# A change to a kernel

A Trainium2 kernel in raw Bass. Each change is traced through the code before it is run; then its result is given, and at the end why.

## The inputs

From the reference program:

~~~python
D_MODEL = 1024
BATCH = 1
SEQ = 256
DEPTH = 2
HEAD_DIM = 64
ROPE_THETA = 10000.0
RMS_EPS = 1e-6
N_BRANCH = 3
A_HEADS = 6
A_WIDTH = A_HEADS * HEAD_DIM
A_BLOCK = 256
A_TOPK = 3
A_QCHUNK = 32
B_HEADS = 6
B_WIDTH = B_HEADS * HEAD_DIM
B_KV_DIM = HEAD_DIM
B_TOPK = 256
B_IDX_HEADS = 4
B_IDX_DIM = HEAD_DIM
B_QCHUNK = 128
C_GROUPS = ((128, 1), (512, 4), (2048, 16))
C_SLOTS = 4
C_HEADS = C_SLOTS * len(C_GROUPS)
C_WIDTH = C_SLOTS * HEAD_DIM
C_BLOCK = 128
IN_SPLITS = (A_WIDTH, A_WIDTH, A_WIDTH, A_WIDTH,
             B_WIDTH, B_KV_DIM, B_KV_DIM, B_WIDTH, B_IDX_HEADS * B_IDX_DIM, B_IDX_DIM, B_IDX_HEADS,
             C_HEADS * HEAD_DIM, C_HEADS * HEAD_DIM, C_HEADS * HEAD_DIM, C_WIDTH,
             N_BRANCH * D_MODEL)
IN_WIDTH = sum(IN_SPLITS)
IN_OFFSETS = tuple(int(o) for o in np.cumsum(IN_SPLITS)[:-1])
CTX_LEN = 256
GRID_W = 64
N_MIXERS = 2
FFN_DIM = 2816
N_FOURIER_GROUPS = 4
FOURIER_GROUP_DIM = D_MODEL // N_FOURIER_GROUPS
N_MOD = 9
def setup_inputs(seed=0):
    out = dict(first_inputs(seed))
    for name, value in second_inputs(seed + 1).items():
        if name != "x":
            out[name + "_2"] = value
    return out
def setup_inputs(seed=0):
    import zlib
    import numpy as np
    out = dict(_drawn_inputs(seed))
    spreads = {}
    factors = {'norm_g': 3.55,
     'final_norm_g': 2.718,
     'ada_b_2': 3.807,
     'norm_g_2': 5.257,
     'final_g_2': 7.962,
     'four_b_2': 55.212}
    for name, (base, spread) in spreads.items():
        noise = np.random.default_rng([zlib.crc32(name.encode()), seed]).standard_normal(out[name].shape)
        drawn = base * np.exp(spread * noise) if base else spread * noise
        out[name] = jnp.asarray(drawn.astype(out[name].dtype))
    for name, factor in factors.items():
        out[name] = (out[name] * factor).astype(out[name].dtype)
    return out
~~~

## The kernel

This version passes the check below. Parts that the changes do not touch are left out, as marked.

~~~python
from contextlib import ExitStack, contextmanager
import numpy as np
import concourse.bass as bass
from concourse import mybir
F32 = mybir.dt.float32
F32R = mybir.dt.float32r
F16 = mybir.dt.float16
BF16 = mybir.dt.bfloat16
ACT = mybir.ActivationFunctionType
ALU = mybir.AluOpType
AX_X = mybir.AxisListType.X
P = 128
D = 1024
KT = D // P
T = 256
TT = T // P
HD = 64
LAYERS = 2
# ... lines 19 to 21 left out
TOPK = 64
FFN = 2816
FT = FFN // P
RING = 4
AHEAD = 3
VG, VW = 3, 408
DOWN = (6, 5, 6, 5)
W8 = (KT * P,) * RING
WV = (2 * VW,) * RING
WD = tuple(k * P for k in DOWN)
CW = KT * P
RH = 4
RDV = 512
ADA = 9 * KT
QK, VN, GATE, MIXG, BR, OUT = 24, 12, 8, 24, 8, 8
PER_LAYER = QK + VN + GATE + MIXG + BR + OUT
PER_D = QK + VN + BR + OUT
PER_A = GATE + MIXG
# ... lines 40 to 49 left out
        for qt in range(TT):
            units.append((qt, [(place(AQ + h), place(AK + h), "tri")], [64 * h], 64 * h))
    for s in range(4):
        for qt in (1, 0):
# ... lines 54 to 58 left out
        for qt in range(TT):
# ... lines 60 to 62 left out
UNITS = softmax_units()
NU = len(UNITS)
# ... lines 65 to 71 stand in the diff
class Tally:
    def __init__(self, start=0):
        self.base, self.n = 0, start
# ... lines 75 to 78 left out
    def now(self):
        return self.base + self.n
@contextmanager
def turns(eng, count, *tallies):
    kept = [(t, t.base, t.n) for t, _ in tallies]
    with eng.Fori(0, count) as i:
        for t, k in tallies:
            t.base = t.base + i * k
        yield i
# ... lines 88 to 94 stand in the diff
        def at(name, shape, dt, offset):
            return nc.alloc_sbuf_tensor_at(name, shape, dt, offset=offset)
# ... lines 97 to 101 left out
        def keep(name, shape, dt=F32):
            t = at(name, shape, dt, top[0])
            top[0] += size(shape, dt)
            return t
        x_at = top[0]
        x = keep("x", [P, 2, KT, T])
        hh = keep("h_high", [P, KT, 2 * T], F32R)
        sg = at("sg", [P, KT, 2 * T], F32, top[0])
# ... lines 110 to 113 left out
        cols = keep("cols", [P, NCOLS])
# ... lines 115 to 117 left out
        mask = keep("mask", [P, MASKW], BF16)
        rope = keep("rope", [P, 2, T])
# ... lines 120 to 126 stand in the diff
        sT = at("sT", [P, 4, T], F32, top[0])
        tn = keep("tn", [P, 2, 2 * T])
# ... lines 129 to 137 left out
        spare = keep("spare", [P, 8])
# ... lines 139 to 146 left out
        a1 = Area(arena)
        rot = a1("rot", [P, QK, T])
        mg = at("mg", [P, 3 * KT, T], F32, arena)
        heads = a1("heads", [P, NPOS // 2 + 1, T])
        vn = a1("vn", [P, TT, VG * VW])
        relu = at("relu", [P, 2, 2 * T], F32, a1.at)
        prob = [a1("prob0", [P, 768]), a1("prob1", [P, 384])]
        idx = at("idx", [P, TT, T], F32, a1.at)
# ... lines 155 to 163 stand in the diff
        a3 = Area(arena)
# ... lines 165 to 177 left out
        for a in (a1, a2, a3, a4):
            assert a.at <= nc.sbuf_top, (a.at, nc.sbuf_top)
        ps = ctx.enter_context(nc.psum_tensor("ps", [P, 8, 512], F32))
# ... lines 181 to 188 stand in the diff
        heads_in = sem("heads_in")
# ... lines 190 to 195 stand in the diff
        lo_done = sem("lo_done")
        chunk_done = sem("chunk_done")
        emptied_d = sem("emptied_d")
        emptied_a = sem("emptied_a")
# ... lines 200 to 207 left out
        act_split = sem("act_split")
# ... lines 209 to 235 left out
        dve_step = sem("dve_step")
# ... lines 237 to 240 left out
        def flat(t, k, lo=None, n=None):
            v = t[:, bass.ds(k, 1), :] if lo is None else t[:, bass.ds(k, 1), lo:lo + n]
            return v.rearrange("p a t -> p (a t)")
        MIX_CHUNK = [3 * (u // 4) + u % 4 if u % 4 < 3 else None for u in range(NU)]
        assert max(c for c in MIX_CHUNK if c is not None) == MIXG - 1
# ... lines 246 to 256 left out
        later = {}
# ... lines 258 to 264 left out
        def xk(k, halves):
# ... lines 266 to 272 stand in the diff
        block = ctx.enter_context(nc.Block())
# ... lines 274 to 284 stand in the diff
                        at_ = sum(widths[0:j]) if widths is WD else 0
                        row = i if widths is WD else RING * i + j
# ... lines 287 to 315 stand in the diff
            load(later["rq"][0], 64, W8, w2_d, KT)
            ffn(3)
            e.wait_ge(normed, 8 * (LAYERS + 1 + 2 * 3 + 1))
# ... lines 319 to 321 left out
        def _(e):
            n_sq, n_scaled, n_normed, n_split = Tally(), Tally(), Tally(), Tally()
# ... lines 324 to 330 stand in the diff
                lap0 = hybrid_lap(m0)
# ... lines 332 to 377 left out
            def col(name, k):
                return cols[:, bass.ds(COLS[name][0] + k, 1)]
            def mod_gains(lj, l, mrow, halves):
                def get(k):
                    return [(gain[:, lj, bass.ds(k, 1), q], mod[:, bass.ds(l * ADA + mrow * KT + k, 1), q])
                            for q in range(halves)]
                return get
# ... lines 385 to 394 stand in the diff
            per = ((n_sq, KT), (n_scaled, KT), (n_normed, KT), (n_split, 2 * KT + KT),
                   (n_relu, TT), (n_exp, NU), (n_copy, NU))
            with turns(e, LAYERS, *per) as L:
# ... lines 398 to 402 left out
                phase(laps("qk"), W8, WV)
                m0 = laps("vn")[0]
                for c in range(AHEAD, VN + AHEAD):
                    split(lap_of[0] + c // RING, m0 + c, c, WV[0] if c < VN else CW)
                    if c == 2 * AHEAD:
# ... lines 408 to 413 left out
                        for jq, half in ((2, 1), (3, 0)):
                            for r in range(2):
                                dst = 64 * half + 32 * r
                                e.dma_start(heads[dst:dst + 32, NPOS // 2, :],
                                            rot[32 * jq:32 * jq + 32, QK - 2 + r, :]).then_inc(heads_in, 16)
                for qt in range(TT):
                    w = P * (qt + 1)
                    e.wait_ge(logits, n_relu())
                    if qt:
                        e.wait_ge(idx_summed, n_relu.now - 1)
# ... lines 424 to 436 stand in the diff
                    e.wait_ge(maxed, n_exp())
                    if u >= 2:
                        e.wait_ge(turned, n_exp.now - 2)
                    e.activation(prob[u % 2][:, 0:w], score_slot(u)[:, 0:w], ACT.Exp, bias=nmax[:, u:u + 1],
                                 scale=HD ** -0.5, accum_out=rsum[:, u:u + 1]).then_inc(exped, 1)
                m0 = laps("mixg")[0]
                exp(0)
                for u in range(NU):
                    c = MIX_CHUNK[u]
                    if c is not None:
                        split(lap_of[0] + (c + AHEAD) // RING, m0 + c + AHEAD, c + AHEAD, CW)
# ... lines 448 to 456 stand in the diff
                        e.wait_ge(weighed, n_copy.now - 2)
                    e.activation(probT[u % 2][:, 0:w], ps[:, 3:5, :].rearrange("p a t -> p (a t)")[:, 0:w],
                                 ACT.Copy).then_inc(copied, 1)
                phase(laps("br"), W8, W8)
# ... lines 461 to 464 left out
            def ffn(f, l, jn, halves, made, width_after):
                norm(halves * T, mod_gains(3 * l + jn, l, 3 * jn, halves), to_hn, True, made)
                base = later[f"up{f}"]
# ... lines 468 to 474 stand in the diff
                phase(base, W8, WD, silu)
# ... lines 476 to 484 left out
            norm(2 * T, mod_gains(4, 1, 3, 2), to_hn, True, after(later["down2"], RING, RING * KT))
            phase(later["rq"], W8, W8)
# ... lines 487 to 493 stand in the diff
            for h in range(RH):
                if h:
                    e.wait_ge(rs_out, 4 * h)
                for b in range(2):
                    e.activation(dec[:, b, :, :], dist[:, b, :, :], ACT.Exp,
                                 scale=lg[:, RH * b + h:RH * b + h + 1]).then_inc(decayed, 1)
# ... lines 500 to 507 left out
        def _(e):
            n_hi, n_nhi = Tally(), Tally()
            e.memset(eps[:, :], EPS).then_inc(eps_set, 1)
# ... lines 511 to 517 stand in the diff
                                wh[:, c % RING, 0:width].bitcast(F32), ALU.subtract).then_inc(lo_done, 1)
            def phase(base, widths, after, extra=None, n_own=()):
# ... lines 520 to 579 left out
        def _(e):
            step = Tally()
            n_std, n_scaled, n_normed, n_nhi, n_nsplit = Tally(), Tally(), Tally(), Tally(), Tally()
            def norm(cols_n, split):
# ... lines 584 to 604 left out
                if split:
                    n_nsplit(KT)
# ... lines 607 to 614 stand in the diff
                e.tensor_tensor(tn[:, 1, 0:T], ps1, sn, ALU.mult).then_inc(dve_step, 1)
                e.tensor_tensor(tn[:, 1, T:2 * T], ps2, cs, ALU.mult).then_inc(dve_step, 1)
                own(4)
# ... lines 618 to 646 stand in the diff
                            last.then_inc(dve_step, 1)
                            step()
                    last.then_inc(emptied_d, 4)
                e.wait_ge(emptied_d, 4 + d0 + VN)
                e.tensor_scalar(iw[:, :, :], vn[:, :, 1216:1220], 1.0 / 16, None, ALU.mult).then_inc(dve_step, 1)
                own(1)
                for qt in range(TT):
# ... lines 654 to 658 left out
                    for h in range(1, 4):
                        last = e.scalar_tensor_tensor(out=acc, in0=relu[:, h % 2, w * (h // 2):w * (h // 2) + w], scalar=iw[:, qt, h:h + 1],
                                                      in1=acc, op0=ALU.mult, op1=ALU.add)
                        if h < 3:
                            last.then_inc(dve_step, 1)
                            own(1)
                    last.then_inc(idx_summed, 1)
                    e.wait_ge(idx_summed, n_relu.now)
# ... lines 667 to 673 stand in the diff
                        e.sem_inc(passed, 1)
# ... lines 675 to 677 left out
                    e.tensor_scalar(pk, acc, TAKEN / 2, NEG, ALU.is_gt, ALU.mult).then_inc(dve_step, 1)
                    own(1)
                    e.tensor_tensor(pk[:, w - P:w], pk[:, w - P:w], tri, ALU.add).then_inc(dve_step, 1)
# ... lines 681 to 688 left out
                def finish(u):
                    qt, _, _, yc = UNITS[u]
# ... lines 691 to 695 left out
                a0 = of_layer("mixg", L)[2]
                maximum(0)
# ... lines 698 to 703 stand in the diff
                            e.wait_ge(emptied_a, 4 + a0 + c + 1)
                            e.tensor_scalar(mg[:, c, :], mg[:, c, :], 1.0, None, ALU.add).then_inc(dve_step, 1)
                            own(1)
                            e.reciprocal(mg[:, c, :], mg[:, c, :])
                        finish(u - 1)
                finish(NU - 1)
                for f in range(KT):
                    e.wait_ge(yT_done, n_yT())
                    e.wait_ge(norm_split, n_nsplit.now + f + 1)
                    e.tensor_tensor(hn[:, f % 2, 0:T], ps[:, f % 4, 0:T], sg[:, f, T:2 * T], ALU.mult).then_inc(dve_step, 1)
                    own(1)
                    e.tensor_copy(hh[:, f, T:2 * T], hn[:, f % 2, 0:T]).then_inc(norm_hi, 1)
# ... lines 716 to 746 stand in the diff
                    for q in range(2):
# ... lines 748 to 753 left out
                        e.tensor_scalar(gate[:, 3 * l + jn, :, q], mod[:, c0 + 2 * KT:c0 + 3 * KT, q],
                                        1.0 if jn == 1 else 0.5, None, ALU.mult).then_inc(dve_step, 1)
# ... lines 756 to 758 left out
            e.scalar_tensor_tensor(out=lg[:, :], in0=cols[:, dc:dc + 8], scalar=-1.0, in1=cols[:, dc:dc + 8],
                                   op0=ALU.mult, op1=ALU.min).then_inc(mod_ready, 1)
            norm(T, False)
            e.wait_ge(context_in, 16)
            n_act = Tally()
            def ffn(f, l, jn, halves):
                norm(halves * T, True)
                w = halves * T
# ... lines 767 to 775 stand in the diff
                        e.tensor_copy(flat(ah, 2 * i + j, 0, w), hn[:, j, 0:w]).then_inc(act_hi, 1)
# ... lines 777 to 783 stand in the diff
                                out=xs, in0=ps[:, j, T * q:T * q + T],
                                scalar=gate[:, 3 * l + jn, bass.ds(2 * i + j, 1), q], in1=xs,
                                op0=ALU.mult, op1=ALU.add)
                            if q < halves - 1:
                                last.then_inc(dve_step, 1)
                                step()
                        last.then_inc(emptied_d, RING)
# ... lines 791 to 798 left out
            for n in range(16):
                b, f = divmod(n, 8)
                e.wait_ge(f2_done, n + 1)
                dst = hh[:, f, T * b:T * b + T]
                e.tensor_copy(dst, ps[:, 4 + n % 4, 0:T]).then_inc(dve_step, 1)
# ... lines 804 to 806 left out
            m0, d0, _, _ = later["four"]
            fb = COLS["four_b"][0]
# ... lines 809 to 815 stand in the diff
                                        cols[:, bass.ds(fb + o, 1)], gate[:, 1, bass.ds(o, 1), q], ALU.add, ALU.mult)\
# ... lines 817 to 819 left out
                    e.tensor_tensor(xs, xs, both(tn[:, 0, :], 2), ALU.add).then_inc(emptied_d, 1)
# ... lines 821 to 825 left out
            for name, dst in (("rq", qT), ("rk", kT)):
# ... lines 827 to 833 stand in the diff
                                e.tensor_copy(flat(kT, RING * i + j + b, T, T), ps[:, j + b, T:2 * T])\
                                    .then_inc(dve_step, 1)
                                step()
                        rotate(ps[:, j, 0:T], ps[:, j + 1, 0:T], rope2[:, 0, :], rope2[:, 1, :],
# ... lines 838 to 844 stand in the diff
                        last.then_inc(dve_step, 1)
                        step()
                last.then_inc(emptied_d, 4)
            for h in range(RH):
# ... lines 849 to 875 left out
                for dv in range(4):
# ... lines 877 to 879 left out
                    e.tensor_tensor(yr[:, dv, :], yr[:, dv, :], sgr[:, f, :], ALU.mult).then_inc(dve_step, 1)
                    own(1)
                    dst = hh[:, f // 2, T * (f % 2):T * (f % 2) + T]
                    e.tensor_copy(dst, yr[:, dv, :]).then_inc(dve_step, 1)
# ... lines 884 to 886 left out
                e.wait_ge(rgn, 4 * h + 4)
# ... lines 888 to 894 stand in the diff
            e.wait_ge(emptied_d, 4 + d0 + 2 * KT)
# ... lines 896 to 898 left out
        def _(e):
# ... lines 900 to 907 left out
            def products(bank, j, tiles, k0, move, lo, n, first, last):
                mh, ml = move
                for t in tiles:
# ... lines 911 to 914 left out
                    e.matmul(ps[:, bank, 0:n], wh[:, j, w], low, start=False, stop=False)
                    end = e.matmul(ps[:, bank, 0:n], wl[:, j, w], hi, start=False,
# ... lines 917 to 929 stand in the diff
                    for j in range(RING):
# ... lines 931 to 938 stand in the diff
                    for t in range(2):
# ... lines 940 to 943 left out
                        e.matmul(out, hh[:, k, tok], wh[:, j, w], start=(first and t == 0), stop=False)
# ... lines 945 to 958 stand in the diff
                        e.wait_ge(lo_done, RING + m0 + 4 * g + c + 1)
                        if g == 2 and c == 0:
                            e.wait_ge(emptied_d, 4 + d0 + 4)
                        natural(c, c, VW, 4 + 2 * (g % 2), TT, c == 0, c == 3).then_inc(chunk_done, 1)
# ... lines 963 to 966 left out
                for qt in range(TT):
                    w = P * (qt + 1)
                    e.wait_ge(emptied_d, 4 + d0 + 4 * (qt + 2))
                    for ih in range(4):
                        pos = IQ + ih
                        key = (24, 0) if pos % 2 == 0 else (23, 1)
                        lo = w * (ih // 2)
# ... lines 974 to 987 stand in the diff
                    w = P * (qt + 1)
                    if u >= 2:
                        e.wait_ge(exped, n_ex.now + u - 1)
                    if u == 20:
                        e.wait_ge(maxed, NU * L + 1)
                    for s, (qp, kp, mk) in enumerate(segs):
                        at_ = w * s
                        bank, lo = 2 * (u % 2) + at_ // 512, at_ % 512
# ... lines 996 to 1035 left out
                for f in range(KT):
                    if f >= 4:
                        e.wait_ge(norm_hi, 3 * KT * L + KT + f - 3)
                    for tt in range(TT):
                        end = e.transpose(ps[:, f % 4, P * tt:P * tt + P], y[:, tt, f * P:f * P + P], ident[:, :])
                    end.then_inc(yT_done, 1)
                e.wait_ge(norm_split, n_split(KT) + 2)
                m0, d0, a0, n = of_layer("br", L)
                e.wait_ge(emptied_a, 4 + a0)
                e.sem_inc(passed, 1)
                with e.Fori(0, n // RING) as i:
                    for j in range(RING):
# ... lines 1048 to 1059 stand in the diff
                w = halves * T
                norm(w, True)
                m0, d0, a0, n = later[f"up{f}"]
                with e.Fori(0, n // RING) as i:
                    for j in range(RING):
# ... lines 1065 to 1071 stand in the diff
                        for j in range(RING):
                            c = RING * o + j
# ... lines 1074 to 1076 left out
                            products(o, j, range(DOWN[j]), sum(DOWN[0:j]), (ah, al), 0, w, j == 0, j == 3)\
                                .then_inc(chunk_done, 1)
# ... lines 1079 to 1167 left out
IN_AT = dict(zip(("a_q", "a_k", "a_v", "a_g", "b_q", "b_k", "b_v", "b_g", "i_q", "i_k", "i_w", "c_q", "c_k", "c_v",
                  "c_g", "m_g"), zip(np.cumsum((0,) + IN_SIZES[:-1]).tolist(), IN_SIZES)))
def tiles(w):
    k, n = w.shape
    return w.reshape(k // P, P, n // P, P).transpose(2, 1, 0, 3).reshape(n // P, P, k)
# ... lines 1173 to 1175 left out
def rows(v):
    return v.reshape(-1, P).transpose(1, 0)
# ... lines 1178 to 1188 left out
    for (name, qt), (at, n) in MASK.items():
# ... lines 1190 to 1198 left out
    col = np.tile(np.arange(64, dtype=f32), rws)
# ... lines 1200 to 1208 left out
def kernel(x, norm_g, w_in, w_br_a, w_br_b, w_br_c, w_out, final_norm_g, c_2, ctx_2, c_ctx_2, ada_w_2, ada_b_2,
# ... lines 1210 to 1213 left out
    from concourse import mybir as _mybir
# ... lines 1215 to 1224 stand in the diff
    qk_cols = []
    for g in range(NPOS // 4):
        for half in range(2):
            for name, h in heads[4 * g:4 * g + 4]:
                at = IN_AT[name][0] + HD * h + 32 * half
# ... lines 1230 to 1234 left out
    w1, wv = [], []
# ... lines 1236 to 1240 left out
    w1, wv = np.concatenate(w1, 0), np.concatenate(wv, 0)
    wu, wd = [], []
# ... lines 1243 to 1247 left out
    wu, wd = np.concatenate(wu, 0), np.concatenate(wd, 0)
    ret = ret_w_in_2[0]
    ro = tiles(ret_w_out_2[0]).reshape(KT, P, 2, CW).transpose(0, 2, 1, 3).reshape(2 * KT, P, CW)
# ... lines 1251 to 1257 stand in the diff
    nc = _bacc.Bacc("TRN2", target_bir_lowering=False, num_devices=1)
# ... lines 1259 to 1267 left out
~~~

## The check

Each version is built for the chip and then run in the instruction-level simulator with its race detector on. The run must end, and the outputs must be finite and agree with the reference within bounds. A version can fail by a data race, a semaphore race, a deadlock, NaN or inf, wrong values, a read of memory that it has not written, or a refusal by the build. The simulator fills memory that was never written with NaN and refuses most reads of bytes that still belong to an earlier tile.

## Change 1, to the kernel above

~~~diff
--- before.py
+++ after.py
@@ -65,7 +65,7 @@
 COLS = {}
 _at = 0
 for _name, _n in (("norm_g", 16), ("final_norm_g", 8), ("norm_g_2", 48), ("final_g_2", 8),
-                  ("four_b", 8), ("ada_b", 144), ("c", 16), ("decay", 8)):
+                  ("four_b", 8), ("ada_b", 144), ("decay", 8)):
     COLS[_name] = (_at, _n)
     _at += _n
 NCOLS = _at
@@ -88,7 +88,7 @@
     for (t, base, n), (_, k) in zip(kept, tallies):
         assert t.n - n == k, (t.n - n, k)
         t.base, t.n = base, n + k * count
-def program(nc, xT_d, cols_d, ada_d, w1_d, wv_d, wu_d, wd_d, w2_d, rope_d, mask_d, ident_d, identb_d,
+def program(nc, xT_d, cols_d, cond_d, ada_d, w1_d, wv_d, wu_d, wd_d, w2_d, rope_d, mask_d, ident_d, identb_d,
             dft_d, rope2_d, dist_d, dmask_d, out_d):
     with ExitStack() as ctx:
         top = [-(-nc.sbuf_base // 64) * 64]
@@ -120,7 +120,6 @@
         mod = keep("mod", [P, LAYERS * ADA, 2])
         gain = keep("gain", [P, LAYERS * 3, KT, 2])
         gate = keep("gate", [P, LAYERS * 3, KT, 2])
-        sc = keep("silu_c", [P, KT, 2])
         eps = keep("eps", [P, 1])
         sq = keep("sq", [P, 2, 2 * T])
         rs = keep("rs", [P, 2 * T])
@@ -155,9 +154,9 @@
         probT = [a1("probT0", [P, 768]), a1("probT1", [P, 384])]
         y = a1("y", [P, TT, D])
         picked = a1("picked", [P, 3 * P], BF16)
-        ada_x = at("ada_x", [P, 2, CW], F32, x_at + 4 * KT * T)
-        ada_a = a1("ada_a", [P, 2, CW])
-        ada = [ada_x[:, 0, :], ada_x[:, 1, :], ada_a[:, 0, :], ada_a[:, 1, :]]
+        ada = at("ada", [P, 2, D], F32, x_at + 4 * KT * T)
+        cb = a1("silu_c", [P, 2, D])
+        ada_prod = a1("ada_prod", [P, D])
         a2 = Area(arena)
         ah = a2("act_high", [P, FT, 2 * T], F32R)
         al = a2("act_low", [P, FT, 2 * T], F32R)
@@ -181,8 +180,10 @@
         def sem(name):
             return ctx.enter_context(nc.semaphore(name))
         landed = [sem(f"landed{j}") for j in range(RING)]
-        ada_landed = [sem(f"ada_landed{j}") for j in range(RING)]
+        ada_landed = [sem(f"ada_landed{j}") for j in range(2)]
         consts_in = sem("consts_in")
+        x_in = sem("x_in")
+        cond_in = sem("cond_in")
         context_in = sem("context_in")
         tables_in = sem("tables_in")
         ret_tables_in = sem("ret_tables_in")
@@ -190,6 +191,7 @@
         ones_set = sem("ones_set")
         eps_set = sem("eps_set")
         c_silu = sem("c_silu")
+        ada_step = sem("ada_step")
         ada_done = sem("ada_done")
         mod_ready = sem("mod_ready")
         hi_done = sem("hi_done")
@@ -266,7 +268,10 @@
             return x[:, 0:halves, bass.ds(k, 1), :].rearrange("p a k t -> p a (k t)")
         def both(ap, halves):
             return ap.rearrange("p (a t) -> p a t", a=halves)
-        ADA_AT = {"qk": 0, "gate": QK, "mixg": QK + GATE, "br": QK + PER_A, "out": QK + PER_A + BR}
+        ALL = tuple(range(RING))
+        RIDERS = {"qk": (0, ALL), "vn": (QK, ALL), "gate": (QK + VN, ALL), "mixg": (QK + VN + GATE, ALL),
+                  "out": (ADA - OUT // 2, (0, 2))}
+        assert QK + VN + GATE + MIXG + OUT // 2 == ADA
         def of_layer(name, L):
             m, d, a, n = hybrid[name]
             return m + L * PER_LAYER, d + L * PER_D, a + L * PER_A, n
@@ -274,11 +279,13 @@
         @block.sync
         def _(e):
             xT = xT_d.rearrange("(k p) t -> p k t", p=P)
-            for dst, src in ((cols[:, :], cols_d), (x[:, 0, :, :], xT[:, :, 0:T]),
+            e.dma_start(x[:, 0, :, :], xT[:, :, 0:T]).then_inc(x_in, 16)
+            e.dma_start(cb[:, :, :], cond_d).then_inc(cond_in, 16)
+            for dst, src in ((cols[:, :], cols_d),
                              (ident[:, :], ident_d), (identb[:, :], identb_d), (mask[:, :], mask_d),
                              (rope[:, :, :], rope_d.rearrange("p (a t) -> p a t", a=2))):
                 e.dma_start(dst, src).then_inc(consts_in, 16)
-            def load(m0, n, widths, src, first, ada0=None):
+            def load(m0, n, widths, src, first, ada0=0, riders=()):
                 with e.Fori(0, n // RING) as i:
                     for j in range(RING):
                         e.wait_ge(lo_done, m0 + RING * i + j + 1)
@@ -287,29 +294,36 @@
                         e.dma_start(raw[:, j, 0:widths[j]],
                                     src[bass.ds(first + row, 1), :, at_:at_ + widths[j]].rearrange("a p n -> p (a n)"))\
                             .then_inc(landed[j], 16)
-                        if ada0 is not None:
-                            e.wait_ge(ada_done, ada0 + RING * i + j + 1)
-                            e.dma_start(ada[j], ada_d[bass.ds(ada0 + RING * i + j, 1)].rearrange("a p n -> p (a n)"))\
-                                .then_inc(ada_landed[j], 16)
+                        if j in riders:
+                            r = ada0 + len(riders) * i + riders.index(j)
+                            e.wait_ge(ada_done, r + 1)
+                            e.dma_start(ada[:, riders.index(j) % 2, :],
+                                        ada_d[bass.ds(r, 1)].rearrange("a p n -> p (a n)"))\
+                                .then_inc(ada_landed[riders.index(j) % 2], 16)
             with e.Fori(0, LAYERS) as L:
                 per = PER_LAYER - VN
-                load(of_layer("qk", L)[0], QK, W8, w1_d, per * L, ADA * L)
-                load(of_layer("vn", L)[0], VN, WV, wv_d, VN * L)
-                load(of_layer("gate", L)[0], per - QK, W8, w1_d, per * L + QK, ADA * L + QK)
-            e.wait_ge(ada_done, RING + LAYERS * ADA)
+                first = {"qk": 0, "gate": QK, "mixg": QK + GATE, "br": QK + GATE + MIXG, "out": per - OUT}
+                for name in ("qk", "vn", "gate", "mixg", "br", "out"):
+                    ada0, riders = RIDERS.get(name, (0, ()))
+                    m0, _, _, n = of_layer(name, L)
+                    if name == "vn":
+                        load(m0, n, WV, wv_d, VN * L, ADA * L + ada0, riders)
+                    else:
+                        load(m0, n, W8, w1_d, per * L + first[name], ADA * L + ada0, riders)
+            e.wait_ge(ada_done, 2 + LAYERS * ADA)
             e.dma_start(x[:, 1, :, :], xT[:, :, T:2 * T]).then_inc(context_in, 16)
             def ffn(f):
                 load(later[f"up{f}"][0], 2 * FT, W8, wu_d, 2 * FT * f)
                 load(later[f"down{f}"][0], RING * KT, WD, wd_d, KT * f)
             ffn(0)
-            e.wait_ge(chunk_done, later["down0"][0] + RING * KT)
+            e.wait_ge(chunk_done, 1 + later["down0"][0] + RING * KT)
             e.dma_start(dft[:, :, :], dft_d[:, 0:4 * T].rearrange("p (a t) -> p a t", a=2)).then_inc(tables_in, 16)
             e.dma_start(dftn[:, :, :, :], dft_d[:, 4 * T:8 * T].rearrange("p (a b t) -> p a b t", a=TT, b=2))\
                 .then_inc(tables_in, 16)
             load(later["four"][0], KT, W8, w2_d, 0)
             ffn(1)
             ffn(2)
-            e.wait_ge(chunk_done, later["down2"][0] + RING * KT)
+            e.wait_ge(chunk_done, 1 + later["down2"][0] + RING * KT)
             e.dma_start(dist[:, :, :, :], dist_d.rearrange("p (a b t) -> p a b t", a=2, b=4)).then_inc(ret_tables_in, 16)
             e.dma_start(dmask[:, :, :, :], dmask_d.rearrange("p (a b t) -> p a b t", a=2, b=2)).then_inc(ret_tables_in, 16)
             e.dma_start(rope2[:, :, :], rope2_d.rearrange("p (a t) -> p a t", a=2)).then_inc(ret_tables_in, 16)
@@ -324,7 +338,7 @@
             def split(lap, mm, c, width):
                 e.wait_ge(landed[c % RING], 16 * lap + 16)
                 if not (isinstance(mm, int) and mm < RING):
-                    e.wait_ge(chunk_done, mm - RING + 1)
+                    e.wait_ge(chunk_done, 1 + mm - RING + 1)
                 e.activation(wh[:, c % RING, 0:width], raw[:, c % RING, 0:width], ACT.Copy).then_inc(hi_done, 1)
             def phase(base, widths, after, empty=None, n_own=()):
                 m0, _, _, n = base
@@ -385,10 +399,11 @@
             def to_hn(k, j, q):
                 return hn[:, j, T * q:T * q + T]
             e.wait_ge(eps_set, 2)
-            e.wait_ge(consts_in, 96)
-            e.activation(sc[:, :, :].rearrange("p k c -> p (k c)"), cols[:, COLS["c"][0]:COLS["c"][0] + 16],
-                         ACT.Silu).then_inc(c_silu, 1)
+            e.wait_ge(cond_in, 16)
+            e.activation(cb[:, :, :], cb[:, :, :], ACT.Silu).then_inc(c_silu, 1)
             e.activation(spare[:, 5:6], eps[:, :], ACT.Copy).then_inc(emptied_a, 4)
+            e.wait_ge(x_in, 16)
+            e.wait_ge(consts_in, 80)
             for c in range(AHEAD):
                 split(0, c, c, CW)
             n_relu, n_exp, n_copy = Tally(), Tally(), Tally()
@@ -424,13 +439,9 @@
                     bank = 6 - 2 * qt
                     e.activation(relu[:, :, 0:2 * w], ps[:, bank:bank + 2, 0:2 * w], ACT.Relu)\
                         .then_inc(relu_done, 1)
-                def mod_column(r, bank):
-                    e.activation(mod[:, bass.ds(r, 1), :].rearrange("p a c -> p (a c)"), ps[:, bank, T:T + 2],
-                                 ACT.Identity, bias=col("ada_b", r), scale=1.0).then_inc(emptied_a, 1)
                 def silu_gate(i, j):
-                    e.wait_ge(chunk_done, of_layer("gate", L)[0] + RING * i + j + 1)
-                    e.activation(flat(sg, RING * i + j, T, T), ps[:, j, 0:T], ACT.Silu)
-                    mod_column(ADA * L + ADA_AT["gate"] + RING * i + j, j)
+                    e.wait_ge(chunk_done, 1 + of_layer("gate", L)[0] + RING * i + j + 1)
+                    e.activation(flat(sg, RING * i + j, T, T), ps[:, j, 0:T], ACT.Silu).then_inc(emptied_a, 1)
                 phase(laps("gate"), W8, W8, silu_gate)
                 def exp(u):
                     w = unit_width(u)
@@ -448,9 +459,8 @@
                     if u + 1 < NU:
                         exp(u + 1)
                     if c is not None:
-                        e.wait_ge(chunk_done, m0 + c + 1)
-                        e.activation(mg[:, c, :], ps[:, 6 + c % 2, 0:T], ACT.Exp, scale=-1.0)
-                        mod_column(ADA * L + ADA_AT["mixg"] + c, 6 + c % 2)
+                        e.wait_ge(chunk_done, 1 + m0 + c + 1)
+                        e.activation(mg[:, c, :], ps[:, 6 + c % 2, 0:T], ACT.Exp, scale=-1.0).then_inc(emptied_a, 1)
                     w = unit_width(u)
                     e.wait_ge(turned, n_copy())
                     if u >= 2:
@@ -468,7 +478,7 @@
                 def silu(i, j):
                     if j % 2 == 0:
                         return
-                    e.wait_ge(chunk_done, base[0] + RING * i + j)
+                    e.wait_ge(chunk_done, 1 + base[0] + RING * i + j)
                     e.wait_ge(emptied_d, 4 + base[1] + RING * i + j - 1 - 2)
                     e.activation(tn[:, j // 2, 0:halves * T], ps[:, j - 1, 0:halves * T], ACT.Silu)\
                         .then_inc(act_step, 1)
@@ -487,7 +497,7 @@
             phase(later["rk"], W8, W8)
             phase(later["rv"], W8, W8)
             def silu_ret(i, j):
-                e.wait_ge(chunk_done, later["rg"][0] + RING * i + j + 1)
+                e.wait_ge(chunk_done, 1 + later["rg"][0] + RING * i + j + 1)
                 e.activation(flat(sgr, RING * i + j), ps[:, j, 0:T], ACT.Silu).then_inc(emptied_a, 1)
             phase(later["rg"], W8, W8, silu_ret)
             e.wait_ge(ret_tables_in, 48)
@@ -511,7 +521,8 @@
             e.memset(ones[:, :], 1.0).then_inc(eps_set, 1)
             e.memset(spare[:, 0:1], 0.0).then_inc(lo_done, RING)
             e.memset(spare[:, 1:2], 0.0).then_inc(norm_split, 2)
-            e.memset(spare[:, 6:7], 0.0).then_inc(ada_done, RING)
+            e.memset(spare[:, 6:7], 0.0).then_inc(ada_done, 2)
+            e.memset(spare[:, 7:8], 0.0).then_inc(chunk_done, 1)
             def split(mm, c, width):
                 e.wait_ge(hi_done, mm + 1)
                 e.tensor_tensor(wl[:, c % RING, 0:width], raw[:, c % RING, 0:width],
@@ -607,8 +618,8 @@
             def own(k):
                 e.wait_ge(dve_step, step(k))
             e.memset(spare[:, 2:3], 0.0).then_inc(emptied_d, 4)
-            e.memset(spare[:, 3:4], 0.0).then_inc(act_split, 1)
-            e.wait_ge(consts_in, 96)
+            e.memset(spare[:, 3:4], 0.0).then_inc(act_split, 2)
+            e.wait_ge(consts_in, 80)
             def rotate(ps1, ps2, cs, sn, out1, out2, ready, count):
                 e.tensor_tensor(tn[:, 0, 0:T], ps1, cs, ALU.mult).then_inc(dve_step, 1)
                 e.tensor_tensor(tn[:, 0, T:2 * T], ps2, sn, ALU.mult).then_inc(dve_step, 1)
@@ -618,29 +629,46 @@
                 e.tensor_tensor(out1, tn[:, 0, 0:T], tn[:, 0, T:2 * T], ALU.subtract).then_inc(dve_step, 1)
                 own(1)
                 e.tensor_tensor(out2, tn[:, 1, 0:T], tn[:, 1, T:2 * T], ALU.add).then_inc(ready, count)
-            def mod_column(r, bank):
-                return e.tensor_scalar(mod[:, bass.ds(r, 1), :].rearrange("p a c -> p (a c)"), ps[:, bank, T:T + 2],
-                                       cols[:, bass.ds(COLS["ada_b"][0] + r, 1)], None, ALU.add)
+            def modulate(name, i, j):
+                ada0, riders = RIDERS[name]
+                if j not in riders:
+                    return
+                slot = riders.index(j) % 2
+                r = layer[0] * ADA + ada0 + len(riders) * i + riders.index(j)
+                lap = layer[0] * (ADA // 2) + ada0 // 2 + i * (len(riders) // 2) + riders.index(j) // 2
+                e.wait_ge(ada_landed[slot], 16 * lap + 16)
+                for q in range(2):
+                    last = e.scalar_tensor_tensor(out=ada_prod[:, :], in0=ada[:, slot, :], scalar=1.0, in1=cb[:, q, :],
+                                                  op0=ALU.mult, op1=ALU.mult,
+                                                  accum_out=mod[:, bass.ds(r, 1), q])
+                    last.then_inc(ada_step, 1) if q == 0 else last.then_inc(ada_done, 1)
+                    if q == 0:
+                        e.wait_ge(ada_step, r + 1)
+                e.wait_ge(ada_done, r + 3)
+            layer = [None]
+            e.wait_ge(c_silu, 1)
             n_relu, n_scored, n_weighed, n_yT = Tally(), Tally(), Tally(), Tally()
             idx_steps = TT * (3 + 1 + 2 * (TOPK // 8) + 2)
-            STEPS_L = 1 + 7 * (QK // 2) + VG + 1 + idx_steps + 2 * NU + MIXG + KT + 5 * BR + OUT
+            STEPS_L = 1 + 5 * (QK // 2) + VG + 1 + idx_steps + 2 * NU + MIXG + KT + 4 * BR
             per = ((step, STEPS_L), (n_std, 1), (n_scaled, KT), (n_normed, KT), (n_nhi, 3 * KT), (n_nsplit, 3 * KT),
                    (n_relu, TT), (n_scored, NU), (n_weighed, NU), (n_yT, KT))
             with turns(e, LAYERS, *per) as L:
+                layer[0] = L
                 norm(T, True)
                 m0, d0, _, _ = of_layer("qk", L)
-                with turns(e, QK // RING, (step, 14)) as i:
+                with turns(e, QK // RING, (step, 10)) as i:
                     for j in (0, 2):
-                        e.wait_ge(chunk_done, m0 + RING * i + j + 2)
+                        e.wait_ge(chunk_done, 1 + m0 + RING * i + j + 2)
                         e.wait_ge(emptied_d, 4 + d0 + RING * i + j)
-                        for b in range(2):
-                            mod_column(ADA * L + RING * i + j + b, j + b).then_inc(dve_step, 1)
-                            step()
                         rotate(ps[:, j, 0:T], ps[:, j + 1, 0:T], rope[:, 0, :], rope[:, 1, :],
                                flat(rot, RING * i + j), flat(rot, RING * i + j + 1), emptied_d, 2)
+                        modulate("qk", i, j)
+                        modulate("qk", i, j + 1)
                 m0, d0, _, _ = of_layer("vn", L)
                 for g in range(VG):
-                    e.wait_ge(chunk_done, m0 + 4 * g + 4)
+                    for j in range(RING):
+                        modulate("vn", g, j)
+                    e.wait_ge(chunk_done, 1 + m0 + 4 * g + 4)
                     for tt in range(TT):
                         last = e.tensor_copy(vn[:, tt, VW * g:VW * g + VW], ps[:, 4 + 2 * (g % 2) + tt, 0:VW])
                         if tt == 0:
@@ -667,7 +695,9 @@
                     tri = mask[:, 0:P]
                     e.tensor_tensor(idx[:, qt, w - P:w], idx[:, qt, w - P:w], tri, ALU.add).then_inc(dve_step, 1)
                     own(1)
-                    for _ in range(TOPK // 8):
+                    for n in range(TOPK // 8):
+                        if n % 2:
+                            modulate("gate", qt, n // 2)
                         e.sem_inc(passed, 1)
                         e.max(top8[:, :], acc).then_inc(dve_step, 1)
                         own(1)
@@ -698,6 +728,8 @@
                 for u in range(NU):
                     if u + 1 < NU:
                         maximum(u + 1)
+                    if MIX_CHUNK[u] is not None:
+                        modulate("mixg", MIX_CHUNK[u] // RING, MIX_CHUNK[u] % RING)
                     if u:
                         c = MIX_CHUNK[u - 1]
                         if c is not None:
@@ -716,31 +748,35 @@
                 n_nhi(KT)
                 n_nsplit(KT)
                 m0, d0, _, _ = of_layer("br", L)
-                with turns(e, BR // RING, (step, 5 * RING), (n_nhi, RING), (n_nsplit, RING)) as i:
+                with turns(e, BR // RING, (step, 4 * RING), (n_nhi, RING), (n_nsplit, RING)) as i:
                     for j in range(RING):
                         bank = 4 * (j % 2)
-                        e.wait_ge(chunk_done, m0 + RING * i + j + 1)
+                        e.wait_ge(chunk_done, 1 + m0 + RING * i + j + 1)
                         for b in range(3):
-                            e.tensor_tensor(tn[:, b // 2, T * (b % 2):T * (b % 2) + T], ps[:, bank + b, 0:T],
-                                            flat(mg, b * KT + RING * i + j), ALU.mult).then_inc(dve_step, 1)
-                        mod_column(ADA * L + ADA_AT["br"] + RING * i + j, bank + 2).then_inc(emptied_d, 1)
+                            last = e.tensor_tensor(tn[:, b // 2, T * (b % 2):T * (b % 2) + T], ps[:, bank + b, 0:T],
+                                                   flat(mg, b * KT + RING * i + j), ALU.mult)
+                            last.then_inc(dve_step, 1) if b < 2 else last.then_inc(emptied_d, 1)
+                        own(2)
+                        e.tensor_tensor(tn[:, 0, 0:T], tn[:, 0, 0:T], tn[:, 0, T:2 * T], ALU.add).then_inc(dve_step, 1)
                         e.wait_ge(emptied_d, 4 + d0 + RING * i + j + 1)
-                        e.tensor_tensor(tn[:, 0, 0:T], tn[:, 0, 0:T], tn[:, 0, T:2 * T], ALU.add).then_inc(dve_step, 1)
-                        own(4)
+                        own(1)
                         e.wait_ge(norm_split, n_nsplit())
                         e.tensor_tensor(hn[:, j % 2, 0:T], tn[:, 0, 0:T], tn[:, 1, 0:T], ALU.add).then_inc(dve_step, 1)
                         own(1)
                         e.tensor_copy(flat(hh, RING * i + j, 0, T), hn[:, j % 2, 0:T]).then_inc(norm_hi, 1)
                         n_nhi()
                 m0, d0, _, _ = of_layer("out", L)
-                with turns(e, OUT // RING, (step, RING)) as i:
+                with turns(e, OUT // RING) as i:
                     for j in range(RING):
-                        e.wait_ge(chunk_done, m0 + RING * i + j + 1)
-                        mod_column(ADA * L + ADA_AT["out"] + RING * i + j, j).then_inc(dve_step, 1)
-                        step()
+                        modulate("out", i, j)
+                        e.wait_ge(chunk_done, 1 + m0 + RING * i + j + 1)
                         xs = xk(RING * i + j, 1)[:, 0, :]
                         e.tensor_tensor(xs, ps[:, j, 0:T], xs, ALU.add).then_inc(emptied_d, 1)
                 e.wait_ge(emptied_d, 4 + d0 + OUT)
+            ab = COLS["ada_b"][0]
+            for q in range(2):
+                e.tensor_tensor(mod[:, :, q], mod[:, :, q], cols[:, ab:ab + LAYERS * ADA], ALU.add).then_inc(dve_step, 1)
+            own(2)
             g0 = COLS["norm_g_2"][0]
             for l in range(LAYERS):
                 for jn in range(3):
@@ -767,9 +803,9 @@
                 m0, d0, _, _ = later[f"up{f}"]
                 with turns(e, 2 * FT // RING, (n_act, 2)) as i:
                     for j in (0, 1):
-                        e.wait_ge(chunk_done, m0 + RING * i + 2 * j + 2)
+                        e.wait_ge(chunk_done, 1 + m0 + RING * i + 2 * j + 2)
                         e.wait_ge(act_step, n_act())
-                        e.wait_ge(act_split, n_act.now - 1)
+                        e.wait_ge(act_split, n_act.now)
                         e.tensor_tensor(hn[:, j, 0:w], tn[:, j, 0:w], ps[:, 2 * j + 1, 0:w], ALU.mult)\
                             .then_inc(emptied_d, 2)
                         e.wait_ge(emptied_d, 4 + d0 + RING * i + 2 * j + 2)
@@ -777,7 +813,7 @@
                 m0, d0, _, _ = later[f"down{f}"]
                 with turns(e, KT // 2, (step, 2 * (halves - 1))) as i:
                     for j in range(2):
-                        e.wait_ge(chunk_done, m0 + 2 * RING * i + RING * j + RING)
+                        e.wait_ge(chunk_done, 1 + m0 + 2 * RING * i + RING * j + RING)
                         for q in range(halves):
                             xs = xk(2 * i + j, 2)[:, q, :]
                             last = e.scalar_tensor_tensor(
@@ -809,7 +845,7 @@
             with turns(e, KT // RING, (step, 2 * RING)) as i:
                 for j in range(RING):
                     o = RING * i + j
-                    e.wait_ge(chunk_done, m0 + RING * i + j + 1)
+                    e.wait_ge(chunk_done, 1 + m0 + RING * i + j + 1)
                     e.wait_ge(emptied_d, 4 + d0 + RING * i + j)
                     for q in range(2):
                         e.tensor_scalar(tn[:, 0, T * q:T * q + T], ps[:, j, T * q:T * q + T],
@@ -827,7 +863,7 @@
                 m0, d0, _, _ = later[name]
                 with turns(e, KT // RING, (step, 14 if name == "rk" else 10)) as i:
                     for j in (0, 2):
-                        e.wait_ge(chunk_done, m0 + RING * i + j + 2)
+                        e.wait_ge(chunk_done, 1 + m0 + RING * i + j + 2)
                         e.wait_ge(emptied_d, 4 + d0 + RING * i + j)
                         if name == "rk":
                             for b in range(2):
@@ -838,7 +874,7 @@
                                flat(dst, RING * i + j, 0, T), flat(dst, RING * i + j + 1, 0, T), emptied_d, 2)
             m0, d0, _, _ = later["rv"]
             for g in range(RH):
-                e.wait_ge(chunk_done, m0 + 4 * g + 4)
+                e.wait_ge(chunk_done, 1 + m0 + 4 * g + 4)
                 for tt in range(2 * TT):
                     last = e.tensor_copy(vr[:, tt, RDV * g:RDV * g + RDV], ps[:, 4 * (g % 2) + tt, :])
                     if tt < 2 * TT - 1:
@@ -888,7 +924,7 @@
             m0, d0, _, _ = later["ro"]
             with turns(e, KT // 2) as i:
                 for j in range(2):
-                    e.wait_ge(chunk_done, m0 + RING * i + 2 * j + 2)
+                    e.wait_ge(chunk_done, 1 + m0 + RING * i + 2 * j + 2)
                     xs = xk(2 * i + j, 1)[:, 0, :]
                     e.scalar_tensor_tensor(out=xs, in0=ps[:, j, 0:T], scalar=gate[:, 4, bass.ds(2 * i + j, 1), 0],
                                            in1=xs, op0=ALU.mult, op1=ALU.add).then_inc(emptied_d, 2)
@@ -917,13 +953,7 @@
                                    stop=(last and t == tiles[-1]))
                 return end
             h = (hh, hl)
-            def modulation(lap, j, bank):
-                e.wait_ge(ada_landed[j], 16 * lap + 16)
-                for k in range(KT):
-                    end = e.matmul(ps[:, bank, T:T + 2], ada[j][:, k * P:k * P + P], sc[:, k, :], start=(k == 0),
-                                   stop=(k == KT - 1))
-                end.then_inc(ada_done, 1)
-            def plain(base, cols_n, freed, lo=0, ada_lap=None):
+            def plain(base, cols_n, freed, lo=0):
                 m0, d0, a0, n = base
                 e.sem_inc(passed, 1)
                 with e.Fori(0, n // RING) as i:
@@ -931,8 +961,6 @@
                         e.wait_ge(lo_done, RING + m0 + RING * i + j + 1)
                         f0 = d0 if freed is emptied_d else a0
                         e.wait_ge(freed, f0 + RING * i + j + 1)
-                        if ada_lap is not None:
-                            modulation(ada_lap + i, j, j)
                         products(j, j, range(KT), 0, h, lo, cols_n, True, True).then_inc(chunk_done, 1)
             def natural(j, c, width, bank, tts, first, last):
                 for tt in range(tts):
@@ -945,14 +973,12 @@
                         e.matmul(out, hh[:, k, tok], wl[:, j, w], start=False, stop=False)
                         end = e.matmul(out, hl[:, k, tok], wh[:, j, w], start=False, stop=(last and t == 1))
                 return end
-            e.wait_ge(c_silu, 1)
             n_y, n_sc, n_ex, n_co = Tally(), Tally(), Tally(), Tally()
             n_relu, n_yTo = Tally(), Tally()
             per = ((n_sq, KT), (n_split, 3 * KT), (n_y, NU), (n_ex, NU), (n_co, NU), (n_relu, TT))
             with turns(e, LAYERS, *per) as L:
                 norm(T, True)
-                lap = {name: at_ // RING + L * (ADA // RING) for name, at_ in ADA_AT.items()}
-                plain(of_layer("qk", L), T, emptied_d, 0, lap["qk"])
+                plain(of_layer("qk", L), T, emptied_d)
                 m0, d0, a0, _ = of_layer("vn", L)
                 for g in range(VG):
                     for c in range(4):
@@ -974,14 +1000,13 @@
                         end = e.matmul(ps[:, 6 - 2 * qt + ih % 2, lo:lo + w],
                                        head((pos // 2, pos % 2), P * qt, P), head(key, 0, w), start=True, stop=True)
                     end.then_inc(logits, 1)
-                plain(of_layer("gate", L), T, emptied_a, 0, lap["gate"])
+                plain(of_layer("gate", L), T, emptied_a)
                 e.wait_ge(relu_done, n_relu(TT))
                 m0, d0, a0, _ = of_layer("mixg", L)
                 e.wait_ge(emptied_a, 4 + a0)
                 def mix_chunk(c):
                     e.wait_ge(lo_done, RING + m0 + c + 1)
                     e.wait_ge(emptied_a, a0 + c + 3)
-                    modulation(lap["mixg"] + c // RING, c % RING, 6 + c % 2)
                     products(6 + c % 2, c % RING, range(KT), 0, h, 0, T, True, True).then_inc(chunk_done, 1)
                 def score(u):
                     qt, segs, _, _ = UNITS[u]
@@ -1048,12 +1073,11 @@
                         e.wait_ge(lo_done, RING + m0 + RING * i + j + 1)
                         e.wait_ge(emptied_d, d0 + RING * i + j + 3)
                         bank = 4 * (j % 2)
-                        modulation(lap["br"] + i, j, bank + 2)
                         products(bank, j, range(0, 3), 0, h, T, T, True, True)
                         products(bank + 1, j, range(3, 6), 0, h, T, T, True, True)
                         products(bank + 2, j, range(6, 8), 0, h, T, T, True, True).then_inc(chunk_done, 1)
                 e.wait_ge(norm_split, n_split(KT) + 2)
-                plain(of_layer("out", L), T, emptied_d, 0, lap["out"])
+                plain(of_layer("out", L), T, emptied_d)
             norm(T, False)
             n_act = Tally()
             def ffn(f, halves):
@@ -1065,7 +1089,7 @@
                         e.wait_ge(lo_done, RING + m0 + RING * i + j + 1)
                         e.wait_ge(emptied_d, d0 + RING * i + j - j % 2 + 2)
                         products(j, j, range(KT), 0, h, 0, w, True, True).then_inc(chunk_done, 1)
-                e.wait_ge(act_split, n_act(FT) + 1)
+                e.wait_ge(act_split, n_act(FT) + 2)
                 m0, d0, a0, n = later[f"down{f}"]
                 with e.Fori(0, n // (2 * RING)) as i:
                     for o in range(2):
@@ -1215,10 +1239,10 @@
     from concourse.bass_utils import run_bass_kernel_spmd as _run
     xT = np.concatenate([x[0].transpose(1, 0), ctx_2[0].transpose(1, 0)], 1)
     decay = np.broadcast_to(ret_decay_2.reshape(1, 8), (P, 8))
-    cc = np.stack([rows(c_2), rows(c_ctx_2)], 2).reshape(P, 16)
+    cond = np.broadcast_to(np.stack([c_2[0], c_ctx_2])[None], (P, 2, D))
     cols = np.concatenate([rows(norm_g), rows(final_norm_g), rows(norm_g_2), rows(final_g_2), rows(four_b_2),
-                           rows(ada_b_2), cc, decay], 1)
-    ada = np.concatenate([tiles(w) for w in ada_w_2], 0)
+                           rows(ada_b_2), decay], 1)
+    ada = np.concatenate([w.transpose(1, 0).reshape(ADA, P, D) for w in ada_w_2], 0)
     heads = ([("a_q", h) for h in range(6)] + [("a_k", h) for h in range(6)] + [("c_q", h) for h in range(12)]
              + [("c_k", h) for h in range(12)] + [("b_q", h) for h in range(6)] + [("i_q", h) for h in range(4)]
              + [("b_k", 0), ("i_k", 0)])
@@ -1251,7 +1275,7 @@
     w2 = np.concatenate([tiles(four_w_2[0]), tiles(ret[:, 0:D]), tiles(ret[:, D:2 * D]),
                          natural_chunks(ret[:, 2 * D:4 * D], RDV), tiles(ret[:, 4 * D:6 * D]), ro], 0)
     rope, mask, dft, rope2, dist, dmask = tables()
-    given = [("xT", xT), ("cols", cols), ("ada", ada), ("w1", w1), ("wv", wv), ("wu", wu), ("wd", wd), ("w2", w2),
+    given = [("xT", xT), ("cols", cols), ("cond", cond), ("ada", ada), ("w1", w1), ("wv", wv), ("wu", wu), ("wd", wd), ("w2", w2),
              ("rope", rope), ("mask", mask.astype(ml_dtypes.bfloat16)), ("ident", np.eye(P, dtype=np.float32)),
              ("identb", np.eye(P, dtype=ml_dtypes.bfloat16)), ("dft", dft), ("rope2", rope2), ("dist", dist),
              ("dmask", dmask)]
~~~

### Trace

1. The diff, in order.
   - `COLS` loses "c"; `cols` shrinks by 64 B and `silu_c` ([P,KT,2], 64 B) goes.
   - `ada` becomes two [P,D] slots in x[:,1]; `cb` [P,2,D] and `ada_prod` [P,D] join arena a1.
   - Semaphores: two `ada_landed`, plus `x_in`, `cond_in`, `ada_step`.
   - `RIDERS` pairs ada tiles with weight loads of qk, vn, gate, mixg, out.
   - Sync: separate x and cond DMAs; `consts_in` now 5 DMAs; riders inside `load`.
   - `chunk_done` gets a +1 seed from Pool, and its waits +1. `act_split` seed goes 1 to 2.
   - ACT: Silu on cb; both `mod_column` calls go.
   - DVE: `modulate` replaces the PE matmuls and `mod_column`; step counts change; `ada_b` is added once at the end.
   - PE: `modulation` and the `c_silu` wait go.
   - Host: `cond` and a transposed `ada`.

2. Rider numbering. QK+VN+GATE+MIXG = 24+12+8+24 = 68, and "out" starts at 72-4 = 68, so r runs 0..71 per layer with no hole. Every `ada0` (0, 24, 36, 44, 68) is even, so slot `riders.index(j) % 2` equals r % 2. The DVE lap is `ada0//2 + i*(len//2) + index//2`: r=0 gives 0, r=3 gives 1, r=47 (mixg i=0, j=3) gives 22+1=23, out i=1 j=2 (r=71) gives 34+1+0=35. Layer 1 adds 36. Each equals r//2, so `16*lap+16` matches the slot's DMA count.

3. Slot reuse. Pool seeds `ada_done` with 2, and each `modulate` adds 1. The load of r waits r+1, meaning modulate r-2 is complete (2+r-1). For r=0 and 1 only the seed can meet the wait, since DVE needs a landed tile first. At most one DMA is in flight per slot semaphore, so the skill's warning about two DMAs sharing one semaphore does not bite. The context DMA into x[:,1] waits 2+144, after every ada read.

4. Inside `modulate`. q=0 writes `ada_prod` and mod[r,0]; `ada_step >= r+1` follows. q=1 rewrites `ada_prod`; `ada_done >= r+3` follows, and 2+r+1 is exactly that. Each rewrite of `ada_prod` is a same-engine write-after-write, and these two waits order it. Both inputs are SBUF tensors starting at partition 0, so its two-quadrant hang cannot apply. Is `accum_out` on `scalar_tensor_tensor` a sum? The Trainium skill does not say for this builder method; a product followed by an add accumulation is the plain reading.

5. Can the load queue deadlock in qk? The load of chunk 4 is followed by ada r=4, which waits for modulate 2; that follows the rotate of chunks 2 and 3, whose raw tiles were already requested. Chunk 5 comes behind r=4, and needs nothing later. In vn, g=0 modulates r=24..27 before its `chunk_done` wait; raw vn 3 needs only the split of qk 23. For g=2, raw vn 11 needs the split of vn 7, whose slot needs vn 3 finished, in g=0. No cycle.

6. Gate. n = 1,3,5,7 gives `n // 2` = 0..3 for qt = 0,1: eight calls, r=36..43. ACT must issue relu after splitting gate 0..2: raw 2 is requested before the wait for r=38, and raw 1 and 2 sit behind r=36 and 37, which wait for modulates 34 and 35 in vn. So relu is reachable without the top-k. Modulate 43 needs raw gate 7, hence the split of gate 3; ACT has issued both relus by then, and they hang on logits and `idx_summed`, not on top-k of qt=1. Closed.

7. Mixg is the tightest. ACT at unit u splits chunk c+3; that raw tile is behind ada c+2, which waits for modulate c. DVE runs modulate c after `maximum(u + 1)`, thus after score(u+1). `e.wait_ge(exped, n_ex.now + u - 1)` for unit u+1 asks for exps through u-1, while exp(u) was issued in ACT's previous trip. The PE loop is left out, but ACT's `exp(u + 1)` stands before its copy of unit u, so the passing order already needs score(u+1) before that copy. First trip: split of mixg 3 waits modulate 0, after scores 0 and 1. Last: c=23 at u=30. No cycle is seen.

8. Out: r=70 at chunk 4 waits for modulate 68, first act of i=0. Next layer's qk r=72 waits for 70, at i=1 j=0. ACT's lookahead splits also stand behind r=71, which waits for 69, and, for the next layer's qk 2, behind r=73, which waits for 71, at i=1 j=2.

9. Steps. A rotate counts 4+1 = 5, two per trip = 10, and 5*(24/2) in `STEPS_L`. A br chunk counts 2+1+1 = 4; waits are own(2), own(1), own(1), with the third product covered by `emptied_d`. Out counts none. The gate calls use `ada_step`, so `idx_steps` stands.

10. Is the `chunk_done` seed ambiguous? The split of dynamic mm=3 now waits 1, which the seed meets; mm=4 waits 2, seed plus chunk 0. PE's first increment needs `lo_done` from a Pool split queued behind the seed memset, so chunk 0 follows the seed. All printed waits carry the 1. For `act_split`, `n_act.now` against seed 2 equals the former minus one against 1, and the final +2 agrees.

11. Removed waits. `consts_in` 80 is five DMAs. ACT waits `x_in` before the loop; other engines' norm work appears to follow ACT's, though its lines are left out. PE's dropped `c_silu` guarded only `sc`. DVE waits `c_silu` before cb. `emptied_a` moves onto the Silu and Exp reads themselves, one per chunk as before. The mod add reads values fenced by `ada_done`, then own(2).

12. Space. a1 grows 4096 B while 128 B go. If NPOS is 48, a1 totals about 24576+25600+9792+4608+4608+8192+768+12288 = 90432 B, against a2's 90112 B. The kept buffers and a3, a4 are partly unseen, so the limit cannot be formed; this remains a risk of the assert.

13. Values: w.T reshaped to (72,128,1024) puts output column 128r+p on partition p, matching mod[p, r]; q order is c, then ctx. Stacking c_2[0] with `c_ctx_2` needs the latter to be one-dimensional; its shape is not printed.

14. No fault is established. The riskiest new access is the ada slot overwritten by DMA while DVE reads it, closed by `e.wait_ge(ada_done, r + 1)`. Residual risks are space and unseen waits. A pass is forecast.

Verdict before the run: it passes the check (chance of passing: 73 in 100).

### Result

The version passed the check.

## Why change 1 passed

A near version deadlocked:

~~~text
DeadlockException: Deadlock detected!
simulate(): machine quiescent with 11 timeline(s) still parked — deadlock:
  Core 0: DVE waits for ACT, ACT waits for SP, SP waits for DVE.
  The program has branches, so an instruction said to be still to come may never run.
  Core 0: DVE is stuck at I-5708 (TensorScalarPtr, kernel.py:735): emptied_a (Sem123) is 12 and must be >= 13. ACT I-1468 (Activation, kernel.py:444) adds 1 on each pass of its loop, and ACT is stuck in that loop at I-1548; 31 more instructions would add to it.
[cut]
~~~

From that version to this one:

~~~diff
--- before.py
+++ after.py
@@ -729,4 +729,6 @@
                     if u + 1 < NU:
                         maximum(u + 1)
+                    if MIX_CHUNK[u] is not None:
+                        modulate("mixg", MIX_CHUNK[u] // RING, MIX_CHUNK[u] % RING)
                     if u:
                         c = MIX_CHUNK[u - 1]
@@ -737,6 +739,4 @@
                             e.reciprocal(mg[:, c, :], mg[:, c, :])
                         finish(u - 1)
-                        if c is not None:
-                            modulate("mixg", c // RING, c % RING)
                 finish(NU - 1)
                 for f in range(KT):
~~~

The weakest place is the mix-gate loop. Before ACT computes gate chunk c it runs `split(lap_of[0] + (c + AHEAD) // RING, m0 + c + AHEAD, c + AHEAD, CW)`. That split needs raw chunk c+3, which SP requests after ada rider c+2. The rider stands behind `e.wait_ge(ada_done, r + 1)`, which is met only once modulate c is done (for c up to 21). So ACT's `emptied_a` increment for chunk c depends on modulate c.

In the passing version modulate c follows `maximum(u + 1)`. It runs one DVE trip before `e.wait_ge(emptied_a, 4 + a0 + c + 1)` for that chunk, so the dependency runs one way.

The near version ran modulate c after that wait and after `finish(u - 1)`. Its message shows DVE at I-5708 with `emptied_a` 12, needing 13. In layer 0 that is seed 4 plus 8 gate chunks, and 4+8+0+1 for c = 0. ACT waits for SP and SP for DVE; by the code the waits are `landed` for chunk 3 and `ada_done` for mixg rider 2, though the printed part of the message names neither.

The deciding rule comes from the code: an in-order queue may not wait for a result that needs its own later instruction.

On a chip. No chip run of this version is shown, and a pass in the simulator leaves that open.

The trace in hindsight. The forecast was right. Step 7 decided it, with the true chain "behind ada c+2, which waits for modulate c". It weighed `maximum` and `exped` but never set that chain against DVE's own `emptied_a` wait, where the near version stuck.

False words. Step 5: "raw vn 3 needs only the split of qk 23". It also sits behind rider 26, hence modulate 24, which stands before the g=0 `chunk_done` wait, so no cycle. Step 7: for c = 22 and 23 no rider c+2 exists; mixg riders end at 23, and raw br 1 and 2 wait on modulate 21 at latest. Step 11: PE's dropped `c_silu` wait did not guard only `sc`; it also put PE behind ACT's earlier `eps_set` and `consts_in` waits. PE's `products` still stand behind those, through `lo_done` and `hi_done`.

Steps 7, 11 and 12 rested partly on left-out lines, and step 13 on an unprinted shape. The pass settles space, the `c_ctx_2` shape and the `accum_out` sum for the check.

To carry over. When prefetches are put on a queue shared with weight loads and their consumer moves to another engine, follow each look-ahead load back to the consumer it waits for, and check that the consumer stands before any wait on a result needing that load.
